# A change to a kernel

A Trainium2 kernel in Tile. Each change is traced through the code before it is run; then its result is given, and at the end why.

## The inputs

From the reference program:

~~~python
D_MODEL = 1024
BATCH = 1
SEQ = 256
DEPTH = 2
GRID_W = 64
CTX_LEN = 256
EPS = 1e-6
ROPE_THETA = 10000.0
ROT_DIM = 32
Q_BLOCK = 128
DA_HEADS = 6
DA_DIM = ROT_DIM
DA_VDIM = 2 * DA_DIM
DA_W = DA_HEADS * DA_VDIM
MLA_HEADS = 6
MLA_Q_RANK = 256
MLA_KV_RANK = 128
MLA_NOPE = 64
MLA_ROPE = ROT_DIM
MLA_VDIM = 64
MLA_W = MLA_HEADS * MLA_VDIM
HG_HEADS = 4
HG_KDIM = 128
HG_VDIM = 64
HG_CHUNK = 64
HG_KW = HG_HEADS * HG_KDIM
HG_VW = HG_HEADS * HG_VDIM
FORGET_FLOOR = 1e-30
D_MIX = DA_W + MLA_W + HG_VW
D_IN = 3 * DA_W + MLA_Q_RANK + MLA_KV_RANK + MLA_ROPE + 3 * HG_KW + 2 * HG_VW
D_FF = 4 * D_MODEL
N_MOD = 6
kernel_name = 'hybrid_parallel_group_dit_block'
_drawn_inputs = setup_inputs
def setup_inputs(seed: int = 0) -> dict:
    key = jax.random.key(seed)
    ks = jax.random.split(key, 24)
    f32 = jnp.float32
    def nrm(k, shape, scale):
        return jax.random.normal(k, shape, f32) * scale
    return {
        'x': nrm(ks[0], (BATCH, SEQ, D_MODEL), 1.0),
        'c': nrm(ks[1], (BATCH, D_MODEL), 1.0),
        'ctx': nrm(ks[2], (BATCH, CTX_LEN, D_MODEL), 1.0),
        'c_ctx': nrm(ks[3], (D_MODEL,), 1.0),
        'w_mod': nrm(ks[4], (DEPTH, D_MODEL, N_MOD * D_MODEL), 0.5 * D_MODEL ** -0.5),
        'b_mod': nrm(ks[5], (DEPTH, N_MOD * D_MODEL), 0.01),
        'g_mix': 1.0 + nrm(ks[6], (DEPTH, D_MODEL), 0.05),
        'g_mlp': 1.0 + nrm(ks[7], (DEPTH, D_MODEL), 0.05),
        'w_in': nrm(ks[8], (DEPTH, D_MODEL, D_IN), D_MODEL ** -0.5),
        'w_out': nrm(ks[9], (DEPTH, D_MIX, D_MODEL), D_MIX ** -0.5),
        'da_lambda': nrm(ks[10], (DEPTH, 4, DA_DIM), 0.1),
        'da_subln_g': 1.0 + nrm(ks[11], (DEPTH, DA_VDIM), 0.05),
        'mla_g_cq': 1.0 + nrm(ks[12], (DEPTH, MLA_Q_RANK), 0.05),
        'mla_g_ckv': 1.0 + nrm(ks[13], (DEPTH, MLA_KV_RANK), 0.05),
        'mla_w_uq': nrm(ks[14], (DEPTH, MLA_Q_RANK, MLA_HEADS * (MLA_NOPE + MLA_ROPE)), MLA_Q_RANK ** -0.5),
        'mla_w_ukv': nrm(ks[15], (DEPTH, MLA_KV_RANK, MLA_HEADS * (MLA_NOPE + MLA_VDIM)), MLA_KV_RANK ** -0.5),
        'hg_lower_bounds': 1.0 + nrm(ks[16], (2, DEPTH, HG_KW), 0.1),
        'hg_norm_g': 1.0 + nrm(ks[17], (DEPTH, HG_VDIM), 0.05),
        'w_ff1': nrm(ks[18], (DEPTH, D_MODEL, D_FF), D_MODEL ** -0.5),
        'w_ff2': nrm(ks[19], (DEPTH, D_FF, D_MODEL), D_FF ** -0.5),
        'g_final': 1.0 + nrm(ks[20], (D_MODEL,), 0.05),
    }
def setup_inputs(seed=0):
    import zlib
    import numpy as np
    out = dict(_drawn_inputs(seed))
    spreads = {}
    factors = {'g_mix': 3.174,
     'da_lambda': 5.566,
     'da_subln_g': 5.664,
     'mla_g_cq': 8.0,
     'mla_g_ckv': 8.0,
     'hg_lower_bounds': 8.0,
     'hg_norm_g': 8.0}
    for name, (base, spread) in spreads.items():
        noise = np.random.default_rng([zlib.crc32(name.encode()), seed]).standard_normal(out[name].shape)
        drawn = base * np.exp(spread * noise) if base else spread * noise
        out[name] = jnp.asarray(drawn.astype(out[name].dtype))
    for name, factor in factors.items():
        out[name] = (out[name] * factor).astype(out[name].dtype)
    return out
~~~

## The kernel

This version passes the check below. Parts that the changes do not touch are left out, as marked.

~~~python
import math
from contextlib import ExitStack
import numpy as np
import concourse.bass as bass
from concourse import mybir
from concourse._compat import with_exitstack
F32 = mybir.dt.float32
F32R = mybir.dt.float32r
I32 = mybir.dt.int32
U8 = mybir.dt.uint8
AF = mybir.ActivationFunctionType
ALU = mybir.AluOpType
AX = mybir.AxisListType
DM = 1024
NTOK = 512
KT = 8
DEPTH = 2
EPS = 1e-6
MAGIC = float(0x5F3759DF)
C_DAQ, C_DAK, C_DAV, C_CQ, C_CKV, C_KR, C_HQ, C_HZF, C_HZB, C_HV = (
    0, 384, 768, 1152, 1408, 1536, 1568, 2080, 2592, 3104)
def mix(t, m, base, nblk, two):
    p = t.ap[0]
    return bass.AP(t.tensor, t.offset + base, [[p[0], p[1]], [2 * m, nblk], [two, 2], [1, m]])
def mixT(t, m, base, nblk, two):
    p = t.ap[0]
    return bass.AP(t.tensor, t.offset + base, [[p[0], p[1]], [2 * m, nblk], [two, 2], [0, m]])
@with_exitstack
def net(ctx: ExitStack, tc, x, c, cx, c_ctx, w_mod, b_mod, g_mix, g_mlp, w_in, w_out, da_lambda, da_subln_g,
        g_cq, g_ckv, w_uq, w_ukv, hg_lb, hg_norm_g, w_ff1, w_ff2, g_final,
        k_ident, k_rot, k_cos, k_sin, k_krc, k_krs, k_mask, out):
    nc = tc.nc
    V, S, G, PE = nc.vector, nc.scalar, nc.gpsimd, nc.tensor
    const = ctx.enter_context(tc.tile_pool(name="const", bufs=1))
    wp = ctx.enter_context(tc.tile_pool(name="wp", bufs=1))
    ap_ = ctx.enter_context(tc.tile_pool(name="act", bufs=1))
    pp = ctx.enter_context(tc.tile_pool(name="pp", bufs=1, space=bass.MemoryType.PSUM))
    def psum(tag, shape=(128, 512)):
        return pp.tile(list(shape), F32, tag=tag, name=tag, bufs={"mm": 4, "sc": 2, "tp": 2}[tag])
    ident = const.tile([128, 128], F32, name="ident")
    rot = const.tile([128, 128], F32, name="rot")
    cosT = const.tile([128, 256], F32, name="cosT")
# ... lines 43 to 49 stand in the diff
    V.memset(zero28, 0.0)
    comb = const.tile([128, 2], F32, name="comb")
    halves = const.tile([128, 2], F32, name="halves")
    V.memset(halves, 0.0)
    for h in range(2):
        V.memset(halves[64 * h:64 * h + 64, h:h + 1], 1.0)
    xT = const.tile([128, KT, NTOK], F32, name="xT")
    csb = const.tile([128, 2, KT], F32, name="csb")
    scm = const.tile([128, KT, 32], F32, name="scm")
    sctx = ExitStack()
    st_ = sctx.enter_context(tc.tile_pool(name="start", bufs=1))
    vec1 = st_.tile([128, 128], F32, name="vec1")
    vec2 = st_.tile([64, 128], F32, name="vec2")
    vT1 = const.tile([128, 128], F32, name="vT1")
    vT2 = const.tile([128, 34], F32, name="vT2")
    S.dma_start(out=csb[:, 0, :], in_=c[0].rearrange("(p k) -> p k", k=KT))
    S.dma_start(out=csb[:, 1, :], in_=c_ctx.rearrange("(p k) -> p k", k=KT))
    nc.sync.dma_start(out=ident, in_=k_ident)
    warm = const.tile([128, 1], F32, name="warm")
    S.activation(out=warm, in_=zero28[:, 0:1], func=AF.Sigmoid)
    xraw = []
    for t in range(4):
        xr = wp.tile([128, 1024], F32, tag="raw", name="raw", bufs=4)
        nc.sync.dma_start(out=xr, in_=(cx[0] if t < 2 else x[0])[128 * (t % 2):128 * (t % 2) + 128, :])
        xraw.append(xr)
    V.memset(scm, 0.0)
    V.memset(vec2, 0.0)
    G.dma_start(out=vec1[0:96, :], in_=b_mod.rearrange("l (i p) -> (l i) p", p=128))
    G.dma_start(out=vec1[96:112, :], in_=g_mix.rearrange("l (i p) -> (l i) p", p=128))
    G.dma_start(out=vec1[112:128, :], in_=g_mlp.rearrange("l (i p) -> (l i) p", p=128))
    G.dma_start(out=vec2[0:8, :], in_=g_final.rearrange("(i p) -> i p", p=128))
    G.dma_start(out=vec2[8:24, :], in_=hg_lb.rearrange("a l (i p) -> (a l i) p", p=128))
    G.dma_start(out=vec2[24:28, :], in_=g_cq.rearrange("l (i p) -> (l i) p", p=128))
    G.dma_start(out=vec2[28:30, :], in_=g_ckv)
    for hf in range(2):
        G.dma_start(out=vec2[30:32, 64 * hf:64 * hf + 64], in_=da_subln_g)
        G.dma_start(out=vec2[32:34, 64 * hf:64 * hf + 64], in_=hg_norm_g)
    csg = const.tile([128, 2, KT], F32, name="csg")
    S.activation(out=csg, in_=csb, func=AF.Sigmoid)
    V.tensor_mul(out=scm[:, :, 0:2].rearrange("p k r -> p r k"), in0=csg, in1=csb)
    modT = [const.tile([128, 2, 48], F32, name=f"modT{l}") for l in range(DEPTH)]
    Gm = [const.tile([128, 2, 2, KT], F32, name=f"Gm{l}") for l in range(DEPTH)]
    def raw_tile():
        return wp.tile([128, 1024], F32, tag="raw", name="raw", bufs=4)
    low = []
    def wunit(W, r0, ks, ranges):
        n = sum(w for _, w in ranges)
        nk = len(ks)
        raw = raw_tile()[:, 0:nk * n].rearrange("p (k f) -> p k f", k=nk)
        runs = [(0, nk)] if ks == tuple(range(ks[0], ks[0] + nk)) else [(i, i + 1) for i in range(nk)]
        for a, b in runs:
# ... lines 101 to 108 left out
        S.copy(out=wh, in_=raw)
        (low.pop() if low else V).tensor_sub(out=wl, in0=raw, in1=wh.bitcast(F32))
        return wh, wl
    def mm3(ps, lh, ll, rh, rl, start, stop):
        PE.matmul(ps, lh, rh, start=start, stop=False)
        PE.matmul(ps, lh, rl, start=False, stop=False)
        PE.matmul(ps, ll, rh, start=False, stop=stop)
    def lin_fm(W, r0, ranges, nk, rhs, T, evac, shift=None, mid=None, late=None, order=None, fine=False, units=()):
# ... lines 117 to 119 left out
        pss = [psum("mm") for _ in range(nt)]
        if shift:
            sps = psum("sc")
        def with_shift(k0, wh, wl):
            for k in range(per):
                for j, w in enumerate((wh, wl)):
                    PE.matmul(sps[0:32, 0:ncol], shift[:, k0 + k, :], w[:, k, :], start=(k0 + k + j == 0),
                              stop=(k0 + k + j == nk))
        def shift_cols():
            cps = psum("tp")
# ... lines 130 to 132 left out
        for k0 in range(0, nk, per):
# ... lines 134 to 143 left out
            if order and end:
                for n, k in enumerate(ks[:-1]):
                    for i in range(nt):
                        mm3(pss[i][:, 0:T], wh[:, n, 128 * i:128 * i + 128], wl[:, n, 128 * i:128 * i + 128], *rhs(k), False, False)
            for i in range(nt):
                for n, k in enumerate(ks):
# ... lines 150 to 172 left out
    def lin_tm(W, ranges, lhs, tiles, evac, nsel):
        n = sum(w for _, w in ranges)
        pss = {t: psum("mm") for t in tiles}
        for k0 in range(0, KT, 2):
            wh, wl = wunit(W, 0, (k0, k0 + 1), ranges)
            for t in tiles:
                w = nsel(t) if nsel else n
                for k in range(2):
                    a, b = lhs(k0 + k, t)
                    ps = pss[t][:, 0:w]
                    st, sp = k0 + k == 0, k0 + k == KT - 1
                    PE.matmul(ps, a, wh[:, k, 0:w], start=st, stop=False)
# ... lines 185 to 193 left out
        V.tensor_scalar(out=mh, in0=ss, scalar1=1.0 / dim, scalar2=EPS, op0=ALU.mult, op1=ALU.add)
        V.tensor_scalar(out=y.bitcast(I32), in0=mh.bitcast(I32), scalar1=-0.5, scalar2=MAGIC, op0=ALU.mult, op1=ALU.add)
# ... lines 196 to 200 left out
    def rows_to_bcast(ps, rstd, n):
        for i in range(n):
            dg = ap_.tile([128, 128], F32, tag="dg", name="dg", bufs=2)
            V.tensor_copy(out=dg, in_=rstd[:, i:i + 1].to_broadcast([128, 128]))
            PE.transpose(ps[:, 128 * i:128 * i + 128], dg, ident)
    def stats(accs, n):
        ps = psum("tp")
        for i in range(n):
            for j, a in enumerate(accs):
# ... lines 210 to 213 left out
    def sq_update(k, T0):
        T = NTOK - T0
        q = ap_.tile([128, 512], F32, tag="nacc" if k == 0 else "ntmp", name="nsq", bufs=1 if k == 0 else 2)
        S.activation(out=q[:, 0:T], in_=xT[:, k, T0:], func=AF.Square)
# ... lines 218 to 228 left out
    class Norm:
# ... lines 230 to 234 left out
        def shift(self):
            src = modT[self.l][:, :, self.sh0:self.sh0 + KT].rearrange("p r k -> p k r")
            if self.T0:
                a, b = self.hh[:, :, 254:256], self.hl[:, :, 254:256]
                S.copy(out=a, in_=src)
# ... lines 240 to 242 left out
            S.copy(out=a[:, :, 4:32], in_=zero28.unsqueeze(1).to_broadcast([128, KT, 28]))
            S.copy(out=a[:, :, 0:2], in_=src)
# ... lines 245 to 263 left out
        def bcast(self):
            n = (NTOK - self.T0) // 128
            ps = psum("tp")
            rows_to_bcast(ps, self.rstd, n)
            self.bc = ap_.tile([128, 512], F32, tag="nacc", name="bc", bufs=1)
            S.copy(out=self.bc[:, 0:128 * n], in_=ps[:, 0:128 * n])
        def apply(self, ps, c):
            T = NTOK - self.T0
# ... lines 272 to 278 left out
        def full(self, k):
            T0, T = self.T0, NTOK - self.T0
            t = ap_.tile([128, 512], F32, tag="ntmp", name="nt", bufs=2)
            for r, a, b in self.streams:
                g, sh = Gm[self.l][:, self.which, r, k:k + 1], modT[self.l][:, r, self.sh0 + k:self.sh0 + k + 1]
                ts, hh = t[:, a - T0:b - T0], self.hh[:, k, a:b]
                if r or T0:
                    S.activation(out=ts, in_=xT[:, k, a:b], func=AF.Copy, scale=g)
                    G.tensor_mul(out=ts, in0=ts, in1=self.bc[:, a - T0:b - T0])
# ... lines 288 to 315 left out
    def mod_group(l, g):
        started.append(1)
        ps = psum("mm")
# ... lines 319 to 329 left out
        V.tensor_copy(out=sb, in_=ps)
        tp = psum("tp")
# ... lines 332 to 346 left out
    def mod_beside(l):
        room = big_tile("room").bitcast(F32)
        for sub in range(6):
# ... lines 350 to 360 left out
            ps = psum("sc")
            for r in range(2):
                for hf in range(2):
                    j = 32 * (2 * r + hf)
                    PE.matmul(ps[j:j + 32, :], ones[:, 0:32], acc[r][:, 512 * hf:512 * hf + 512], start=True, stop=True,
                              tile_position=(0, j))
# ... lines 367 to 369 left out
            tp = psum("tp")
# ... lines 371 to 385 left out
    xss = st_.tile([128, 4], F32, name="xss")
    for t in range(4):
        xsq = st_.tile([128, 1024], F32, tag="xsq", name="xsq", bufs=2)
        S.activation(out=xsq, in_=xraw[t], func=AF.Square, accum_out=xss[:, t:t + 1])
        for hf in range(2):
            tp = psum("tp")
# ... lines 392 to 395 left out
    tp = psum("tp")
    PE.transpose(tp[:, 0:128], vec1, ident)
    V.tensor_copy(out=vT1, in_=tp[:, 0:128])
    N0 = Norm(0, 0, 0, big_tile("hh"), big_tile("hl"))
    N0.rstd = rstd_small(xss, 4, DM)
    N0.bcast()
    mps = psum("sc")
    wm = w_mod[0].rearrange("(p k) (s f) -> p k s f", k=KT, s=6)
    def first_part(n):
        for k in range(KT):
            raw = st_.tile([128, 2, 256], F32, tag="mraw", name="mraw", bufs=24)
            nc.sync.dma_start(out=raw, in_=wm[:, k, 0:2, 256 * n:256 * n + 256])
            for j in range(4):
                PE.matmul(mps[32 * j:32 * j + 32, 128 * n:128 * n + 128], scm[:, k, :],
                          raw[:, j // 2, 128 * (j % 2):128 * (j % 2) + 128], start=(k == 0), stop=(k == KT - 1))
        yield
        sb = st_.tile([128, 128], F32, tag="psb", name="psb", bufs=2)
        V.tensor_copy(out=sb, in_=mps[:, 128 * n:128 * n + 128])
        yield
        tp = psum("tp")
        PE.transpose(tp[:, 0:128], sb, ident)
        tv = tp[:, 0:128].rearrange("p (s j q) -> p q s j", s=2, j=2)
        bv = vT1[:, 0:16].rearrange("p (s k) -> p s k", s=2)
        ks = slice(2 * n, 2 * n + 2)
        for r in range(2):
            mv = modT[0][:, r, 0:16].rearrange("p (s k) -> p s k", s=2)
            V.tensor_add(out=mv[:, :, ks], in0=tv[:, r], in1=bv[:, :, ks])
            V.scalar_tensor_tensor(out=Gm[0][:, 0, r, ks], in0=mv[:, 1, ks], scalar=1.0,
                                   in1=vT1[:, 96 + 2 * n:98 + 2 * n], op0=ALU.add, op1=ALU.mult)
        for k in range(2 * n, 2 * n + 2):
            N0.full(k)
    first_ev, zunits, zr = [], [], [(C_HZF, 256), (C_HZB, 256)]
    zgen = lin_fm(w_in[0], 0, zr, KT, N0.parts, 512, lambda i, ps: first_ev[0](i, ps), fine=True, units=zunits)
    parts = [first_part(n) for n in range(4)]
    def zunit():
        zunits.append(wunit(w_in[0], 0, (2 * len(zunits), 2 * len(zunits) + 1), zr))
    def zsteps(n):
        for _ in range(n):
            next(zgen)
    next(parts[0])
    next(parts[0])
    zunit()
    drain(parts[0])
    for n in range(1, 4):
        zsteps(1)
        next(parts[n])
        next(parts[n])
        zunit()
        zsteps(1)
        drain(parts[n])
        zsteps(2)
    tp = psum("tp")
    PE.transpose(tp[:, 0:64], vec2, ident[0:64, 0:64])
    V.tensor_copy(out=vT2, in_=tp[:, 0:34])
    V.tensor_scalar(out=vT2[:, 24:28], in0=vT2[:, 24:28], scalar1=96 ** -0.5, scalar2=None, op0=ALU.mult)
# ... lines 451 to 457 stand in the diff
    lb1 = const.tile([128, 2, 4], F32, name="lb1")
    oml = const.tile([128, 2, 4], F32, name="oml")
    lam_init = [0.8 - 0.6 * math.exp(-0.3 * l) for l in range(DEPTH)]
    def lambdas_and_bounds(pool):
        lamv = pool.tile([128, DEPTH, 4, 32], F32, name="lamv")
        lp = pool.tile([128, DEPTH, 2, 32], F32, name="lp")
        ls = pool.tile([128, DEPTH, 2], F32, name="ls")
        lbt = pool.tile([128, 2, 2, 4], F32, name="lbt")
        lbm = pool.tile([128, 2, 4], F32, name="lbm")
        G.dma_start(out=lamv, in_=da_lambda.partition_broadcast(128))
        lv = lamv.rearrange("p l (a b) d -> p l a b d", b=2)
        V.tensor_mul(out=lp, in0=lv[:, :, :, 0, :], in1=lv[:, :, :, 1, :])
        V.tensor_reduce(out=ls, in_=lp, axis=AX.X, op=ALU.add)
        S.activation(out=ls, in_=ls, func=AF.Exp)
        V.tensor_sub(out=neglam, in0=ls[:, :, 1], in1=ls[:, :, 0])
        for l in range(DEPTH):
            V.tensor_scalar(out=neglam[:, l:l + 1], in0=neglam[:, l:l + 1], scalar1=-lam_init[l], scalar2=None, op0=ALU.add)
            V.tensor_scalar(out=vT2[:, 30 + l:31 + l], in0=vT2[:, 30 + l:31 + l], scalar1=1.0 - lam_init[l], scalar2=None,
                            op0=ALU.mult)
        lbv = vT2[:, 8:24].rearrange("p (a l h) -> p a l h", a=2, l=2)
        V.tensor_max(out=lbm, in0=lbv[:, :, 0, :], in1=lbv[:, :, 1, :])
        for l in range(2):
            V.tensor_sub(out=lbt[:, :, l, :], in0=lbv[:, :, l, :], in1=lbm)
        S.activation(out=lbt, in_=lbt, func=AF.Exp)
        V.tensor_add(out=lbm, in0=lbt[:, :, 0, :], in1=lbt[:, :, 1, :])
        V.reciprocal(out=lbm, in_=lbm)
        for l in range(2):
            V.tensor_mul(out=lbt[:, :, l, :], in0=lbt[:, :, l, :], in1=lbm)
        V.tensor_add(out=lb1, in0=lbt[:, :, 0, :], in1=lbt[:, :, 1, :])
        V.tensor_sub(out=lb1, in0=lb1, in1=lbt[:, :, 0, :])
        V.tensor_scalar(out=oml, in0=lb1, scalar1=-1.0, scalar2=1.0, op0=ALU.mult, op1=ALU.add)
    sctx.close()
    def fill(n=1):
        while n > 0 and fillers:
            try:
                next(fillers[0])
                n -= 1
            except StopIteration:
                fillers.pop(0)
    def fill_end():
        if fillers and started:
            while started and fillers:
                fill(1)
    def fill_all():
        while fillers:
            fill(1)
    def layer(l):
        last = l == DEPTH - 1
        T0q = 256 if last else 0
        Tq = NTOK - T0q
        qtiles = [2, 3] if last else [0, 1, 2, 3]
# ... lines 509 to 511 left out
        lp_ = lctx.enter_context(tc.tile_pool(name=f"ly{l}", bufs=1))
        dap = lctx.enter_context(tc.tile_pool(name=f"da{l}", bufs=1))
        hp = hctx.enter_context(tc.tile_pool(name=f"hg{l}", bufs=1))
# ... lines 515 to 526 left out
        def pump(gs, n):
            for _ in range(n):
                while gs and not step(gs[0]):
                    gs.pop(0)
        Fg = [hp.tile([128, 2, 2, 2, 2, 128], F32, name=f"Fg{g}") for g in range(2)]
        KE = [hp.tile([128, 2, 2, 2, 2, 128], F32, name=f"KE{g}") for g in range(2)]
        prs = [1] if last else [0, 1]
        pr0, qt0 = prs[0], qtiles[0]
        hq = [hp.tile([128, len(prs), 2, 2, 128], F32, name=f"hq{g}") for g in range(2)]
        hv = hp.tile([128, 4, 256], F32, name="hv")
        gt = hp.tile([128, nq, 256], F32, name="gt")
        obuf = lp_.tile([128, nq, 256], F32, name="obuf") if last else raw_tile().rearrange("p (t f) -> p t f", t=4)
        def ev_z(d, g):
            def ev(i, ps, sp=None):
                h = 2 * g + i
                fo = Fg[g][:, :, d, :, i, :]
                ko = KE[g][:, :, d, :, i, :]
                if sp is None:
                    pv = ps.rearrange("p (r c t) -> p r c t", r=2, c=2)
                    S.activation(out=fo, in_=pv, func=AF.Sigmoid)
                    S.activation(out=ko, in_=pv, func=AF.Sigmoid, scale=-1.0)
                else:
                    t, c = NA.apply(ps, sp)
                    pv = t.rearrange("p (r c t) -> p r c t", r=2, c=2)
                    for r in range(2):
                        V.tensor_scalar(out=pv[:, 1 - r], in0=pv[:, 1 - r], scalar1=c[:, r:r + 1], scalar2=None, op0=ALU.add)
                    S.activation(out=fo, in_=pv, func=AF.Sigmoid)
                    S.activation(out=ko, in_=pv, func=AF.Sigmoid, scale=-1.0)
                if l:
                    V.tensor_scalar(out=fo, in0=fo, scalar1=oml[:, d, h:h + 1], scalar2=lb1[:, d, h:h + 1],
                                    op0=ALU.mult, op1=ALU.add)
                    (V if sp is None else G).tensor_scalar(out=ko, in0=ko, scalar1=oml[:, d, h:h + 1], scalar2=None,
                                                           op0=ALU.mult)
                V.tensor_scalar(out=fo, in0=fo, scalar1=1e-30, scalar2=None, op0=ALU.max)
            return ev
        def ev_first(i, ps, sp=None):
            ev_z(i // 2, 0)(i % 2, ps, sp)
        def ev_hq(g):
            def ev(i, ps):
                S.copy(out=hq[g][:, :, :, i, :], in_=ps.rearrange("p (r c t) -> p r c t", c=2, t=128))
            return ev
        def ev_hv(t, ps):
            S.copy(out=hv[:, t, :], in_=ps[:, 0:256])
            if t in qtiles:
                S.activation(out=gt[:, t - qt0, :], in_=ps[:, 256:512], func=AF.Sigmoid)
                V.tensor_mul(out=gt[:, t - qt0, :], in0=gt[:, t - qt0, :], in1=ps[:, 256:512])
        hgs = {}
        D = 512
        def hg_intra(g, pr):
            withq = pr in prs
# ... lines 577 to 621 stand in the diff
                    qm = mix(QP[:], m, D, 4 * nb, m - D)
                    V.tensor_mul(out=qm, in0=qm, in1=mixT(fc, m, D + m, 4 * nb, -D - m))
                fa = fc.rearrange("p d h (b t m) -> p (d h b) t m", t=2, m=m)
                V.tensor_mul(out=fa[:, :, 0, 0], in0=fa[:, :, 0, 0], in1=fa[:, :, 1, 0])
# ... lines 626 to 632 stand in the diff
            up = psum("sc", (128, 2, 4, 64))
            for d in range(2):
                cs = [d] if pr == 1 else [0, 1]
                tp = psum("tp", (128, 4, 128))
# ... lines 637 to 643 stand in the diff
                    for h in range(2):
                        hd = 2 * g + h
                        PE.matmul(up[:, d, 2 * c + h, :], kt[:, 2 * c + h, :], hv[:, 2 * pr + c, 64 * hd:64 * hd + 64],
                                  start=True, stop=True)
            def push(d, c, Sp):
                Sn = hp.tile([128, 2, 64], F32, tag=f"S{d}", name=f"S{d}", bufs=4)
                u = up[:, d, 2 * c:2 * c + 2, :]
                if Sp is None:
                    V.tensor_copy(out=Sn, in_=u)
                else:
                    V.tensor_mul(out=Sn, in0=Sp, in1=Fg[g][:, pr, d, c, :, 0:1].to_broadcast([128, 2, 64]))
                    V.tensor_add(out=Sn, in0=u, in1=Sn)
                return Sn
            Sfm, Sbm = push(0, 0, Sf), push(1, 1, Sb)
            Sout = (push(0, 1, Sfm), push(1, 0, Sbm)) if pr == 0 else None
            yield
            if pr in prs:
                QP, AT = hgs[g, pr]["QP"], hgs[g, pr]["AT"]
                op = psum("sc", (128, 2, 2, 64))
                for c in range(2):
                    for h in range(2):
                        hd = 2 * g + h
                        terms = [(AT[:, 2 * c + h, :], hv[:, 2 * pr + c, 64 * hd:64 * hd + 64])]
                        a, b = (Sf, Sbm) if c == 0 else (Sfm, Sb)
                        if a is not None:
                            terms.append((QP[:, 0, 2 * c + h, :], a[:, h, :]))
                        if b is not None:
                            terms.append((QP[:, 1, 2 * c + h, :], b[:, h, :]))
                        for i, (x1, x2) in enumerate(terms):
                            PE.matmul(op[:, c, h, :], x1, x2, start=(i == 0), stop=(i == len(terms) - 1))
                S.copy(out=obuf[:, 2 * (pr - pr0):2 * (pr - pr0) + 2, 128 * g:128 * g + 128], in_=op.rearrange("p c h e -> p c (h e)"))
                yield
# ... lines 676 to 682 stand in the diff
            r = rstd_small(ss, 8, 64)
            V.tensor_mul(out=o, in0=o, in1=r.unsqueeze(2).to_broadcast([128, 8, 64]))
            V.tensor_mul(out=o, in0=o, in1=gt[:, 2 * (pr - pr0):2 * (pr - pr0) + 2, :].rearrange("p c (h e) -> p (c h) e", h=4))
        have = set()
        def hg_gen():
            for g in range(2):
                while g and "g1" not in have:
                    yield
                yield from hg_intra(g, 0)
                while "hv" not in have:
                    yield
                S0 = yield from hg_inter(g, 0, (None, None))
                if g and not last:
                    hg_gate(0)
                    yield
                yield from hg_intra(g, 1)
                yield from hg_inter(g, 1, S0)
            hg_gate(1)
            yield
        dav = dap.tile([128, 4, 384], F32, name="dav")
        krt = lp_.tile([128, 4, 32], F32, name="krt")
        def ev_dav(t, ps):
            S.copy(out=dav[:, t, :], in_=ps[:, 0:384])
            if t < 2:
                V.tensor_copy(out=krt[:, t, :], in_=ps[:, 384:416])
            else:
                i = t - 2
                ks = dap.tile([128, 32], F32, tag="ks", name="ks", bufs=2)
                V.tensor_copy(out=ks, in_=ps[:, 384:416])
                kv = ks.rearrange("p (a b f) -> p a b f", a=2, b=2)
                sv = krs[:, i, :].rearrange("p (a b f) -> p a b f", a=2, b=2)
                t2 = dap.tile([128, 2, 2, 8], F32, tag="kt2", name="kt2", bufs=2)
                for b in range(2):
                    V.tensor_mul(out=t2[:, :, b, :], in0=kv[:, :, 1 - b, :], in1=sv[:, :, b, :])
                V.tensor_mul(out=ks, in0=ks, in1=krc[:, i, :])
                V.tensor_add(out=krt[:, t, :], in0=ks, in1=t2.rearrange("p a b f -> p (a b f)"))
        def rope_evac(dst, ps, n, scale=1.0):
            if n > 256:
                S.activation(out=dst[:, 0:n - 256], in_=ps[:, 0:n - 256], func=AF.Copy, scale=scale)
            xr = dap.tile([128, 256], F32, tag="rx", name="rx", bufs=1)
            S.activation(out=xr, in_=ps[:, n - 256:n], func=AF.Copy, scale=scale)
            rp = psum("tp")
            PE.matmul(rp[:, 0:256], rot, xr, start=True, stop=True)
            V.tensor_mul(out=dst[:, n - 256:n], in0=rp[:, 0:256], in1=sinT)
            V.tensor_mul(out=xr, in0=xr, in1=cosT)
            V.tensor_add(out=dst[:, n - 256:n], in0=dst[:, n - 256:n], in1=xr)
        dsc = 32 ** -0.5
        DT = []
        daqk, dsplit, dstage = [], {}, {}
        def da_split(p):
            r = []
            for t, n, tag in zip(daqk[p], (Tq, 512), ("fz", "ntmp")):
                h = ap_.tile([128, 512], F32R, tag=tag, name="dah", bufs=2)[:, 0:n]
                b = t.bitcast(F32R)
                S.copy(out=h, in_=t)
                V.tensor_sub(out=b, in0=t, in1=h.bitcast(F32))
                r.append((h, b))
            dsplit[p] = r
        def da_stage(p, h):
            (qh, ql), (kh, kl) = dsplit[p]
            pool = dap if last else DT[0]
            Q3 = pool.tile([96, 2, Tq], F32R, tag="Q3", name="Q3", bufs=2)
            K3 = pool.tile([96, 2, 512], F32R, tag="K3", name="K3", bufs=2)
            for q, T, parts in ((nc.sync, Q3, (qh, ql, qh)), (G, K3, (kh, kh, kl))):
                for i, src in enumerate(parts):
# ... lines 748 to 753 left out
        def spread(f, n, ft):
            F = ft[:, 0:64 * n].rearrange("p (n e) -> p n e", e=64)
            V.tensor_copy(out=F, in_=f.unsqueeze(2).to_broadcast([128, n, 64]))
            ps = psum("tp")
# ... lines 758 to 760 left out
        def turned(P, nk, pool, tag, cp):
            tp = psum("tp")
# ... lines 763 to 767 left out
        def da_step(p, h, qi, qt, res):
# ... lines 769 to 773 left out
            def A():
# ... lines 775 to 778 left out
                nb = DT[0].tile([128, 2], F32, tag="nb", name="nb", bufs=3)
# ... lines 780 to 782 left out
                for cc in range(2):
                    ps = psum("mm")
                    PE.matmul(ps[:, 0:W], Q3[:, cc, q0:q0 + 128], K3[:, cc, 0:W], start=True, stop=True)
                    V.tensor_reduce(out=nb[:, cc:cc + 1], in_=ps[:, 0:W], axis=AX.X, op=ALU.max, negate=True)
                    pss.append(ps)
                P = []
                for cc, sm in ((1, s1), (0, s0)):
                    pt = ptile(cc)
                    S.activation(out=pt[:, 0:W], in_=pss[cc][:, 0:W], func=AF.Exp, bias=nb[:, cc:cc + 1], accum_out=sm)
                    P.append(pt)
# ... lines 793 to 797 left out
            def B():
                s.PT = turned(s.P, nk, DT[0], "PT", S.copy)
            s.A, s.B = A, B
            return s
        def da_post(p, o, sm):
            n = 2 * nq
            sq = ptile("f")
            S.activation(out=sq[:, 0:Tq], in_=o, func=AF.Square)
            ss = psum("tp")
            for i in range(nq):
                PE.matmul(ss[:, 2 * i:2 * i + 2], sq[:, 128 * i:128 * i + 128], halves, start=True, stop=True)
# ... lines 809 to 814 left out
        def turn_y(k, o, sm, gain=None):
# ... lines 816 to 818 left out
            if gain is None:
                S.copy(out=yh, in_=o)
# ... lines 821 to 824 left out
        def da_steps():
            for p in range(3):
                res = {}
                for h in range(2):
                    for qi, qt in enumerate(qtiles):
# ... lines 830 to 841 left out
        def emit_y(k, src, gain):
            tp = psum("tp")
            for i, qt in enumerate(qtiles):
# ... lines 845 to 848 left out
        streams = [(0, 256, 512)] if last else [(1, 0, 256), (0, 256, 512)]
        def ev_res(gofs, k0, sq):
            def ev(i, ps):
# ... lines 852 to 856 left out
                if sq:
                    sq_update(k, T0q)
            return ev
        def proj_out(k0, nk, ncol, sq):
            rhs_y = lambda k: (ydst['h'][:, k0 + k, T0q:], ydst['l'][:, k0 + k, T0q:])
            order = {8: ((0, 1), (3, 4), (6, 7), (5, 2)), 6: ((0, 1), (3, 4), (5, 2)), 2: None}[nk]
            for cc in range(DM // ncol):
                yield from lin_fm(w_out[l], 128 * k0, [(ncol * cc, ncol)], nk, rhs_y, Tq, ev_res(16, ncol // 128 * cc, sq),
                                  order=order)
        hgq, daq = [], []
        RH = (4 if last else 4) / 12288
# ... lines 868 to 876 left out
        def ev_cq(i, ps):
            S.copy(out=cq[i][:, 0:Tq], in_=ps)
        def ev_ckv(i, ps):
            S.copy(out=ckv, in_=ps)
# ... lines 881 to 884 left out
        def norm_latents():
            sq = ap_.tile([128, 512], F32, tag="ntmp", name="lsq", bufs=2)
            S.activation(out=sq, in_=ckv, func=AF.Square)
            r = rstd_small(stats([sq], 4), 4, 128)
            bc = psum("tp")
# ... lines 890 to 895 left out
            bc = psum("tp")
# ... lines 897 to 901 left out
        def do_pair(p):
# ... lines 903 to 906 left out
            daqk.append((qT, kT))
            if p == 0:
                da_split(0)
                if last:
# ... lines 911 to 916 left out
        if l == 0:
            first_ev.append(ev_first)
# ... lines 919 to 923 left out
        hgq.append(hg_gen())
# ... lines 925 to 940 left out
        mp = mctx.enter_context(tc.tile_pool(name=f"mla{l}", bufs=1))
        DT.append(mctx.enter_context(tc.tile_pool(name=f"dt{l}", bufs=1)))
        if not last:
# ... lines 944 to 949 left out
        if last:
# ... lines 951 to 955 left out
        for i in range(2):
            raw = raw_tile()[:, 0:576]
            nc.sync.dma_start(out=raw, in_=w_uq[l, 128 * i:128 * i + 128, :])
            S.copy(out=uqh[:, i, :], in_=raw)
# ... lines 960 to 962 left out
        S.copy(out=ukh, in_=raw)
        V.tensor_sub(out=ukl, in0=raw, in1=ukh.bitcast(F32))
        ckh = mp.tile([128, 512], F32R, name="ckh")
        ckl = mp.tile([128, 512], F32R, name="ckl")
        S.copy(out=ckh, in_=ckv)
        V.tensor_sub(out=ckl, in0=ckv, in1=ckh.bitcast(F32))
        cqh = mp.tile([128, 2, Tq], F32R, name="cqh")
        cql = []
        for i in range(2):
            cql.append(lp_.tile([128, 512], F32R, tag="lat", name="cql", bufs=3))
            S.copy(out=cqh[:, i, 0:Tq], in_=cq[i][:, 0:Tq])
# ... lines 974 to 976 left out
        if last:
# ... lines 978 to 980 left out
        else:
# ... lines 982 to 985 left out
            def ptile(cc):
                turns[cc].append(turns[cc].pop(0))
                return turns[cc][0]
        kp = psum("sc")
        for t in range(4):
            PE.matmul(kp[64:96, 128 * t:128 * t + 128], krt[:, t, :], ident, start=True, stop=True, tile_position=(0, 64))
        NKB = 2
        kbufs = [mp.tile([96, 512], F32, name="mk0"), lp_.tile([128, 512], F32, tag="lat", name="mk1", bufs=3)[0:96, :]]
        for kb in kbufs:
            S.copy(out=kb[64:96, :], in_=kp[64:96, :])
        def mla_head(hd, n):
            kb = kbufs[n % NKB]
            ps = psum("mm")
            mm3(ps[0:64, :], ukh[:, 128 * hd:128 * hd + 64], ukl[:, 128 * hd:128 * hd + 64], ckh, ckl, True, True)
            S.copy(out=kb[0:64, :], in_=ps[0:64, :])
            ps = psum("mm")
# ... lines 1002 to 1005 left out
            S.copy(out=qb[:, 0:Tq], in_=ps[0:96, 0:Tq])
            x0 = Tq - 256
            rp = psum("tp")
            PE.matmul(rp[64:96, 0:256], rot[64:96, 64:96], qb[64:96, x0:Tq], start=True, stop=True, tile_position=(64, 64))
            t2 = mp.tile([96, 256], F32, tag="mt2", name="mt2", bufs=2)
            V.tensor_mul(out=t2[64:96, :], in0=rp[64:96, 0:256], in1=sinT[64:96, :])
            G.tensor_mul(out=qb[64:96, x0:Tq], in0=qb[64:96, x0:Tq], in1=cosT[64:96, :])
            G.tensor_add(out=qb[64:96, x0:Tq], in0=qb[64:96, x0:Tq], in1=t2[64:96, :])
# ... lines 1014 to 1018 left out
        for t in range(4):
            ps = psum("mm")
# ... lines 1021 to 1025 left out
            S.copy(out=mv[:, t, :], in_=ps[:, 0:384])
        def mla_step(p, h, qi, qt, res):
# ... lines 1028 to 1032 left out
            def A():
# ... lines 1034 to 1037 left out
                nb = mp.tile([128, 1], F32, tag="mnb", name="mnb", bufs=3)
                ps = psum("sc")
                PE.matmul(ps[:, 0:W], qb[:, q0:q0 + 128], kb[:, 0:W], start=True, stop=True)
                V.tensor_reduce(out=nb, in_=ps[:, 0:W], axis=AX.X, op=ALU.max, negate=True)
                s.P = mp.tile([128, 512], F32, tag="mP", name="mP", bufs=2)
                S.activation(out=s.P[:, 0:W], in_=ps[:, 0:W], func=AF.Exp, bias=nb, accum_out=res["s"][:, qi, h:h + 1])
            def B():
                s.PT = turned(s.P, nk, mp, "mPT", S.copy if (last and qi or qi == 0) else V.tensor_copy)
            def C():
                d = s.mate
                op = psum("sc")
                for j in range(nk):
                    js = slice(128 * j, 128 * j + 128)
                    for PT, v, c, r in ((d.PT, dav, 2 * p + 1 - h, 1 - h), (s.PT, mv, hd, h)):
                        PE.matmul(op[64 * r:64 * r + 64, 0:128], v[:, j, 64 * c:64 * c + 64], PT[:, js], start=(j == 0),
                                  stop=(j == nk - 1), tile_position=(0, 64 * r))
                for r, o in ((1 - h, d.res["o"]), (h, res["o"])):
                    S.copy(out=o[64 * r:64 * r + 64, q0:q0 + 128], in_=op[64 * r:64 * r + 64, 0:128])
            s.A, s.B, s.C = A, B, C
            return s
        def mla_steps():
            order = [1, 0, 3, 2, 5, 4]
            for p in range(3):
                res = {}
                for h in (1, 0):
                    for qi, qt in enumerate(qtiles):
# ... lines 1064 to 1080 left out
        beside = [proj_out(6, 2, 256, False)] if last else []
        final = proj_out(0, 6 if last else KT, 512, True)
# ... lines 1083 to 1105 left out
        if last:
            low.extend([G] * 3)
# ... lines 1108 to 1113 left out
        with tc.tile_pool(name=f"mlp{l}", bufs=1) as fp:
            NM = Norm(l, 1, T0q, fp.tile([128, KT, 512], F32R, name="mhh"), fp.tile([128, KT, 512], F32R, name="mhl"))
            drain(final)
            beside = None if last else mod_beside(1)
# ... lines 1118 to 1121 left out
            for grp in range(2):
                hid = {}
                def ev_ff(j0):
                    def ev(i, ps, sp=None):
                        a = fp.tile([128, Tq], F32R, tag="fa", name="fa", bufs=16)
                        b = fp.tile([128, Tq], F32R, tag="fb", name="fb", bufs=16)
                        if sp is None:
# ... lines 1129 to 1136 left out
                        S.copy(out=a[:, 0:Tq], in_=t[:, 0:Tq])
# ... lines 1138 to 1140 left out
                if grp == 0:
                    drain(NM.first(w_ff1[l], [(0, 512)], ev_ff(0), not last))
                for cc in range(0 if grp else 2, 8):
                    ev = ev_ff(2 * cc)
                    if last:
# ... lines 1146 to 1150 left out
                for cc in range(4):
                    g = lin_fm(w_ff2[l], 2048 * grp, [(256 * cc, 256)], 16, rhs_f, Tq, ev_res(40, 2 * cc, grp == 1))
                    if last and grp and cc == 3:
                        step(g)
                        step(g)
                        obs = [fp.tile([128, 1024], F32, name=f"ob{t}") for t in range(2)]
                        final_rows(range(6), obs)
                    run(g)
            if beside:
                drain(beside)
            if last:
                final_norm(obs)
    turned_x = {}
    def final_rows(ks, obs):
        for k in ks:
            S.activation(out=xT[:, k, 256:], in_=xT[:, k, 256:], func=AF.Copy, scale=vT2[:, k:k + 1])
        for t in range(2):
            for k in ks:
                h = t, k // 4
                if h not in turned_x:
                    turned_x[h] = psum("mm" if k // 4 else "sc")
                PE.transpose(turned_x[h][:, 128 * (k % 4):128 * (k % 4) + 128], xT[:, k, 256 + 128 * t:384 + 128 * t], ident)
        if ks[0] == 0:
            for t in range(2):
                (V.tensor_copy, S.copy)[t](out=obs[t][:, 0:512], in_=turned_x[t, 0])
    def final_norm(obs):
        ss = stats([acc_state["a"], acc_state["b"]], 2)
        r = rstd_small(ss, 2, DM)
        final_rows(range(6, 8), obs)
        for t, q in enumerate((nc.sync, nc.scalar)):
            V.tensor_scalar(out=obs[t][:, 0:512], in0=obs[t][:, 0:512], scalar1=r[:, t:t + 1], scalar2=None, op0=ALU.mult)
            S.activation(out=obs[t][:, 512:1024], in_=turned_x[t, 1], func=AF.Copy, scale=r[:, t:t + 1])
            for hf in range(2):
                q.dma_start(out=out[0, 128 * t:128 * t + 128, 512 * hf:512 * hf + 512], in_=obs[t][:, 512 * hf:512 * hf + 512])
    fillers += [mod_group(0, 1), mod_group(0, 2)]
    layer(0)
    fill_all()
    layer(1)
def constants():
    f32 = np.float32
    pos = np.arange(256)
    inv = (f32(10000.0) ** (-np.arange(8, dtype=f32) / f32(8))).astype(f32)
    ang = np.stack([(pos // 64).astype(f32)[:, None] * inv, (pos % 64).astype(f32)[:, None] * inv], axis=1)
    cos, sin = np.cos(ang).astype(f32), np.sin(ang).astype(f32)
    cos32 = np.repeat(cos[:, :, None, :], 2, axis=2).reshape(256, 32)
    sin32 = np.repeat(sin[:, :, None, :], 2, axis=2).reshape(256, 32)
    sgn = np.concatenate([np.stack([-sin, sin], axis=2).reshape(256, 32)], axis=0)
    R = np.zeros((128, 128), f32)
    for b in range(4):
        for a in range(2):
            for f in range(8):
                i1 = 32 * b + 16 * a + f
                i2 = i1 + 8
                R[i2, i1] = -1.0
# ... lines 1205 to 1212 stand in the diff
        "k_cos": np.tile(cos32.T, (4, 1)).copy(),
        "k_sin": np.tile(sin32.T, (4, 1)).copy(),
        "k_krc": cos32.reshape(2, 128, 32).transpose(1, 0, 2).copy(),
        "k_krs": sgn.reshape(2, 128, 32).transpose(1, 0, 2).copy(),
        "k_mask": np.stack(masks, axis=1).astype(f32),
    }
_INS = ['x', 'c', 'ctx', 'c_ctx', 'w_mod', 'b_mod', 'g_mix', 'g_mlp', 'w_in', 'w_out', 'da_lambda', 'da_subln_g',
        'mla_g_cq', 'mla_g_ckv', 'mla_w_uq', 'mla_w_ukv', 'hg_lower_bounds', 'hg_norm_g', 'w_ff1', 'w_ff2', 'g_final']
_OUTS = [((1, 256, 1024), 'float32')]
def kernel(**inputs):
    import numpy as _np
    import concourse.bacc as _bacc
    import concourse.tile as _tile
    from concourse import mybir as _mybir
    from concourse.bass_utils import run_bass_kernel_spmd as _run
    nc = _bacc.Bacc("TRN2", target_bir_lowering=False, num_devices=1)
    arrays, args = {}, []
    consts = constants()
    for name in _INS + list(consts):
        a = _np.ascontiguousarray(inputs[name] if name in inputs else consts[name])
        arrays[f"in_{name}_dram"] = a
        args.append(nc.dram_tensor(f"in_{name}_dram", a.shape, _mybir.dt.from_np(a.dtype), kind="ExternalInput").ap())
    for i, (shape, dtype) in enumerate(_OUTS):
        dt = _mybir.dt.from_np(_np.dtype(dtype))
        args.append(nc.dram_tensor(f"out_{i}_dram", shape, dt, kind="ExternalOutput").ap())
    with _tile.TileContext(nc) as tc:
        net(tc, *args)
    r = _run(nc, [arrays], core_ids=[0])
    got = tuple(r.results[0][f"out_{i}_dram"] for i in range(len(_OUTS)))
    return got[0]
~~~

## The check

Each version is built for the chip and then run in the instruction-level simulator with its race detector on. The run must end, and the outputs must be finite and agree with the reference within bounds. A version can fail by a data race, a semaphore race, a deadlock, NaN or inf, wrong values, a read of memory that it has not written, or a refusal by the build. The simulator fills memory that was never written with NaN and refuses most reads of bytes that still belong to an earlier tile. Tile gives a tile its slot at its first write; tiles of one tag take their slots in the order in which the code first writes them, while other ready work may be reordered; a deadlock over slots is found when the kernel is built.

## Change 1, to the kernel above

~~~diff
--- before.py
+++ after.py
@@ -43,7 +43,7 @@
     sinT = const.tile([128, 256], F32, name="sinT")
     krc = const.tile([128, 2, 32], F32, name="krc")
     krs = const.tile([128, 2, 32], F32, name="krs")
-    masks = const.tile([128, 5, 128], U8, name="masks")
+    masks = const.tile([128, 6, 128], U8, name="masks")
     ones = const.tile([128, 128], F32, name="ones")
     V.memset(ones, 1.0)
     zero28 = const.tile([128, 28], F32, name="zero28")
@@ -451,7 +451,7 @@
     V.tensor_add(out=comb, in0=ident[:, 0:2], in1=ident[:, 2:4])
     for tl, src in ((rot, k_rot), (cosT, k_cos), (sinT, k_sin), (krc, k_krc), (krs, k_krs)):
         nc.sync.dma_start(out=tl, in_=src)
-    maskf = st_.tile([128, 5, 128], F32, name="maskf")
+    maskf = st_.tile([128, 6, 128], F32, name="maskf")
     nc.sync.dma_start(out=maskf, in_=k_mask)
     G.tensor_copy(out=masks, in_=maskf)
     neglam = const.tile([128, DEPTH], F32, name="neglam")
@@ -577,45 +577,54 @@
             fc = Fg[g][:, pr].rearrange("p d c h t -> p d (c h) t")
             kc = KE[g][:, pr].rearrange("p d c h t -> p d (c h) t")
             hgs[g, pr] = st = {}
+            pend = []
+            def blocks(near):
+                ps = psum("sc", (128, 2, 4, 32))
+                for n, (kk, qq) in enumerate(pend):
+                    for h in range(4):
+                        for j in range(0, 128, 32):
+                            PE.matmul(ps[j:j + 32, n, h, :], kk[:, h, j:j + 32], qq(h, j), start=True, stop=True,
+                                      tile_position=(0, j))
+                for n in range(2):
+                    if near[n] is None:
+                        S.copy(out=NR, in_=ps[:, n])
+                    else:
+                        V.copy_predicated(out=NR, mask=masks[:, near[n], 0:32].unsqueeze(1).to_broadcast([128, 4, 32]),
+                                          data=ps[:, n])
+                pend.clear()
             if withq:
                 qc = hq[g][:, pr - pr0].rearrange("p c h t -> p (c h) t")
                 st["QP"] = QP = hp.tile([128, 2, 4, 128], F32, tag="QP", name="QP", bufs=2)
-                st["AT"] = AT = hp.tile([128, 4, 128], F32, tag="AT", name="AT", bufs=2)
-                kd = hp.tile([128, 4, 128], F32, tag="Kt", name="kd", bufs=2)
+                NR = hp.tile([128, 4, 32], F32, tag="NR", name="NR", bufs=1)
+                kd = hp.tile([128, 4, 128], F32, tag="Kt", name="kd", bufs=3)
                 V.tensor_add(out=kd, in0=kc[:, 0], in1=kc[:, 1])
                 V.tensor_mul(out=QP, in0=fc, in1=qc.unsqueeze(1).to_broadcast([128, 2, 4, 128]))
-                ps = psum("sc", (128, 4, 128))
-                for h in range(4):
-                    PE.matmul(ps[:, h, :], kd[:, h, :], qc[:, h, :], start=True, stop=True)
-                S.copy(out=AT, in_=ps)
+                pend.append((kd, lambda h, j: qc[:, h, j:j + 32]))
                 psb = None
                 yield
             for lv, m in enumerate((1, 2, 4, 8, 16, 32, 64)):
                 nb = 64 // m
                 if withq:
                     if m <= 16:
-                        Kt = hp.tile([128, 4, 128], F32, tag="Kt", name="Kt", bufs=2)
+                        Kt = hp.tile([128, 4, 128], F32, tag="Kt", name="Kt", bufs=3)
                         S.copy(out=Kt.rearrange("p h (b t m) -> p (h b) t m", t=2, m=m), in_=mix(kc, m, 0, 4 * nb, m + D))
-                    if m <= 8:
-                        ps = psum("sc", (128, 4, 128))
-                        for h in range(4):
-                            PE.matmul(ps[:, h, :], Kt[:, h, :], mix(QP[:], m, 128 * h + D, nb, m - D), start=True, stop=True)
-                        V.copy_predicated(out=AT, mask=masks[:, lv, :].unsqueeze(1).to_broadcast([128, 4, 128]), data=ps)
+                        if m in (2, 8):
+                            Qt = hp.tile([128, 4, 128], F32, tag="Kt", name="Qt", bufs=3)
+                            S.copy(out=Qt.rearrange("p h (b t m) -> p (h b) t m", t=2, m=m),
+                                   in_=mix(QP[:], m, D, 4 * nb, m - D))
+                            pend.append((Kt, lambda h, j, Qt=Qt: Qt[:, h, j:j + 32]))
+                        else:
+                            pend.append((Kt, lambda h, j, m=m: mix(QP[:], m, 128 * h + D + j, 16 // m, m - D)))
+                            blocks([None, 0] if m == 1 else [lv - 1, lv])
                     else:
-                        if m == 16:
+                        if m == 32:
                             psb = psum("sc", (128, 4, 128))
                         for h in range(4):
-                            if m == 16:
-                                for j in range(0, 128, 32):
-                                    PE.matmul(psb[j:j + 32, h, j:j + 32], Kt[:, h, j:j + 32],
-                                              mix(QP[:], m, 128 * h + D + j, 1, m - D), start=True, stop=True,
-                                              tile_position=(0, j))
-                            else:
-                                for j in range(0, 128, 2 * m):
-                                    PE.matmul(psb[j:j + m, h, j + m:j + 2 * m], kc[:, 0, h, j:j + m],
-                                              QP[:, 0, h, j + m:j + 2 * m], start=True, stop=True, tile_position=(0, j))
-                                    PE.matmul(psb[j + m:j + 2 * m, h, j:j + m], kc[:, 1, h, j + m:j + 2 * m],
-                                              QP[:, 1, h, j:j + m], start=True, stop=True, tile_position=(0, j + m))
+                            for j in range(0, 128, 2 * m):
+                                PE.matmul(psb[j:j + m, h, j + m:j + 2 * m], kc[:, 0, h, j:j + m],
+                                          QP[:, 0, h, j + m:j + 2 * m], start=True, stop=True, tile_position=(0, j))
+                                PE.matmul(psb[j + m:j + 2 * m, h, j:j + m], kc[:, 1, h, j + m:j + 2 * m],
+                                          QP[:, 1, h, j:j + m], start=True, stop=True, tile_position=(0, j + m))
                 km = mix(kc, m, 0, 4 * nb, m + D)
                 V.tensor_mul(out=km, in0=km, in1=mixT(fc, m, m, 4 * nb, D - m))
                 if withq:
@@ -626,7 +635,10 @@
                 if m < 16 or not withq:
                     yield
             if withq:
-                V.copy_predicated(out=AT, mask=masks[:, 4, :].unsqueeze(1).to_broadcast([128, 4, 128]), data=psb)
+                st["AT"] = AT = hp.tile([128, 4, 128], F32, tag="AT", name="AT", bufs=1 if last else 2)
+                for j in range(0, 128, 32):
+                    G.tensor_copy(out=AT[j:j + 32, :, j:j + 32], in_=NR[j:j + 32])
+                V.copy_predicated(out=AT, mask=masks[:, 5, :].unsqueeze(1).to_broadcast([128, 4, 128]), data=psb)
                 yield
         def hg_inter(g, pr, Sin):
             Sf, Sb = Sin
@@ -637,7 +649,7 @@
                 for c in cs:
                     for h in range(2):
                         PE.transpose(tp[:, 2 * c + h, :], KE[g][:, pr, d, c, h, :], ident)
-                kt = hp.tile([128, 4, 128], F32, tag="Kt", name="ktok", bufs=2)
+                kt = hp.tile([128, 4, 128], F32, tag="Kt", name="ktok", bufs=3)
                 sl = slice(2 * cs[0], 2 * cs[-1] + 2)
                 S.copy(out=kt[:, sl, :], in_=tp[:, sl, :])
                 for c in cs:
@@ -676,7 +688,7 @@
             return Sout
         def hg_gate(pr):
             o = obuf[:, 2 * (pr - pr0):2 * (pr - pr0) + 2, :].rearrange("p c (h e) -> p (c h) e", h=4)
-            sq = hp.tile([128, 8, 64], F32, tag="Kt", name="osq", bufs=2)
+            sq = hp.tile([128, 8, 64], F32, tag="Kt", name="osq", bufs=3)
             ss = hp.tile([128, 8], F32, tag="oss", name="oss", bufs=2)
             S.activation(out=sq, in_=o, func=AF.Square)
             V.tensor_reduce(out=ss, in_=sq, axis=AX.X, op=ALU.add)
@@ -1205,8 +1217,9 @@
                 R[i1, i2] = 1.0
     s = np.arange(128)[:, None]
     t = np.arange(128)[None, :]
-    masks = [((s // (2 * m) == t // (2 * m)) & (s // m != t // m)) for m in (1, 2, 4, 8)]
-    masks.append(s // 16 != t // 16)
+    r = s % 32
+    masks = [((r // (2 * m) == t // (2 * m)) & (r // m != t // m)) for m in (1, 2, 4, 8, 16)]
+    masks.append(s // 32 != t // 32)
     return {
         "k_ident": np.eye(128, dtype=f32),
         "k_rot": R,
~~~

### Trace

1. Hunks in order.
- `masks` (SBUF, U8) grows from 5 to 6 planes.
- `maskf` (pool `st_`) grows from 5 to 6 planes; the DMA from `k_mask` and the GpSimd copy follow.
- `hg_intra`: new `pend`, `blocks`, PSUM tile `psum("sc", (128, 2, 4, 32))`, SBUF tile `NR` [128, 4, 32], new `Qt` under tag `Kt`. Tag `Kt` goes from 2 to 3 slots. The `kd` matmuls and `S.copy(out=AT, in_=ps)` are removed. `psb` is now taken at m == 32.
- Tail of `hg_intra`: `AT` is created here, `bufs=1 if last else 2`, written by four GpSimd copies and one `copy_predicated` with plane 5.
- `ktok` and `osq`: tag `Kt`, `bufs=3`.
- `constants`: five planes built from `r = s % 32`, a sixth `s // 32 != t // 32`.

2. Shapes of the masks. The list has 5 + 1 = 6 planes, and `np.stack(masks, axis=1)` gives [128, 6, 128], equal to `maskf` and `masks`. `blocks` uses planes 0 (m = 1), 1 and 2 (m = 4, lv = 2), 3 and 4 (m = 16, lv = 4). Plane index equals lv of the level that it selects. In columns 0:32, plane 0 on partition 33 has r = 1 and is true at t = 0 only, the partner inside the diagonal block. The indices agree.

3. `pend` by hand. Before the loop: `pend = [kd]`. m = 1 appends `Kt`, `blocks([None, 0])` runs two entries and clears. m = 2 appends (`Kt`, `Qt`). m = 4 appends and runs. m = 8 and m = 16 repeat this. Each call has exactly two entries, matching `range(2)`. Is the deferred level computed from stale or updated data? At m = 2, `S.copy(out=Kt...)` and `S.copy(out=Qt...)` stand before `V.tensor_mul(out=km...)` and `V.tensor_mul(out=qm...)`, so both are snapshots taken before the in-place update. At m = 1, 4, 16 `blocks` is traced before the update of `QP`, so its direct `mix(QP[:], ...)` read is ordered ahead of it by Tile's read-before-write tracking. The moving pattern has `16 // m` blocks × 2 × m = 32 columns from base `128 * h + D + j`, the same columns as the slice j:j+32 of the old 128-wide pattern.

4. Slots of tag `Kt`, 3 slots. First writes: `kd` (1 live), `Kt` m=1 (2 live), both read by the first `blocks`. `Kt` m=2 takes the third slot, `Qt` m=2 waits on `kd`, whose readers are already traced; `Kt` m=4 waits on `Kt` m=1. Three tiles are live at the m = 4 call, and again at m = 16 (`Kt` 8, `Qt` 8, `Kt` 16). `ktok` and `osq` are written by `hg_inter` and `hg_gate`, which `hg_gen` runs in sequence after `hg_intra`. The peak is 3 of 3, with no cycle inside the tag.

5. PSUM in `blocks`. The tile is 2 × 4 × 32 × 4 B = 1 KiB per partition, inside one bank. For n in 0..1, h in 0..3, j in 0, 32, 64, 96 the outputs `ps[j:j + 32, n, h, :]` cover all 128 partitions and all 256 columns. Every matmul has `start=True, stop=True`; the Trainium skill, "PSUM — Partial Sum Buffer", states that such a start clears bits and leaves data, so earlier blocks survive. All use row position 0 with differing column tiles, which that page allows in one bank. The readers `S.copy(out=NR...)` and `V.copy_predicated(out=NR...)` are ordered through `NR` and the bank tracker. `psb` is held across no `yield` now: `if m < 16 or not withq` is false at 32 and 64.

6. `NR`. The first call does `S.copy(out=NR, in_=ps[:, 0])`, a write of the whole tile, before any predicated write. With one slot, the next `NR` waits for the four GpSimd reads, which are traced earlier. Its readers `G.tensor_copy(out=AT[j:j + 32, :, j:j + 32], in_=NR[j:j + 32])` have SBUF operands only and start at the same partition, legal for GpSimd; they read nothing that the previous GpSimd copy wrote.

7. `psb` coverage. m = 32: j = 0 writes [0:32, 32:64] and [32:64, 0:32]; j = 64 writes [64:96, 96:128] and [96:128, 64:96]. m = 64 writes [0:64, 64:128] and [64:128, 0:64]. That is 4 + 8 = 12 off-diagonal 32 × 32 blocks per h. The four diagonal blocks were written by the removed `if m == 16:` branch, `psb[j:j + 32, h, j:j + 32]`. No line of the new code writes them. The operand `data=psb` of `V.copy_predicated(out=AT, mask=masks[:, 5, :]..., data=psb)` names all [128, 4, 128] elements, so it includes `psb[0:32, 0, 0:32]`. Plane 5 is false there, so those values would not reach `AT`, but the mask is a separate operand and the data access pattern still spans these bytes. Who owns them? Tag `sc` has 2 slots, used already by `mps` and by the `blocks` tiles, which write columns 0:256 on all partitions; `psb[0:32, 0, 0:32]` is columns 0:32. Those bytes last belonged to an earlier `sc` tile. This is a read of bytes that `psb` never wrote, the kind the simulator refuses. It is met at the tail of the first call with `withq` true, layer 0, g = 0, pr = 0, on every schedule.

8. `AT` before the same instruction. The GpSimd copies write only the four diagonal blocks; the full `S.copy(out=AT, in_=ps)` is gone. The predicated copy supplies the other twelve blocks under plane 5, so the union covers `AT` in value. If the predicated write counts as a read of its destination, the off-diagonal bytes of `AT` are also unwritten at that instruction; the Trainium skill does not say. Either reading points to the same instruction and the same class of fault as step 7.

9. `AT` slots. In the last layer `prs = [1]`: `AT` of (g=0, pr=1) is read in `hg_inter(0, 1)` before `hg_intra(1, 1)` writes the next one, so one slot suffices. Layer 0 keeps two.

10. Space. Per partition in pool `hg`: `Kt` +2048 B, `NR` +512 B, `AT` −2048 B in the last layer; `masks` +128 B, `maskf` +512 B. The total cannot be formed, because several allocations are in lines left out. A refusal for space in layer 0 remains possible and is unshown.

11. Weighing. Masks, pairing, slots and `blocks` coverage close, and the arithmetic would be right. A build refusal for space would come first but is only possible. The read of the unwritten diagonal blocks of `psb` through `data=psb` follows from printed lines on every schedule. The build is expected to succeed and the simulator to stop at that `copy_predicated` in layer 0 for a read of another tile's bytes.

Verdict before the run: it reads memory that it has not written, or goes out of bounds (chance of passing: 17 in 100).

### Result

The version read memory that it had not written, or went out of bounds.

~~~text
RuntimeError: Attempt to read data for psum tensor sc_941 (id: 30) accessed memory that's potentially conflicting with
  - sc_217 (line 39, id: 11)
  - sc_838 (line 39, id: 28)
~~~

## Trying a fix

Step 7 found it: sc_941 (id 30) is the tile being read, likely psb; sc_217 (id 11) and sc_838 (id 28) are earlier owners of the slot. A repair can keep the unwritten diagonal blocks out of the read. Plain strip copies also spare step 8's predicated write into AT.

~~~diff
--- before.py
+++ after.py
@@ -639,5 +639,7 @@
                 for j in range(0, 128, 32):
                     G.tensor_copy(out=AT[j:j + 32, :, j:j + 32], in_=NR[j:j + 32])
-                V.copy_predicated(out=AT, mask=masks[:, 5, :].unsqueeze(1).to_broadcast([128, 4, 128]), data=psb)
+                    for a, b in ((0, j), (j + 32, 128)):
+                        if a < b:
+                            V.tensor_copy(out=AT[j:j + 32, :, a:b], in_=psb[j:j + 32, :, a:b])
                 yield
         def hg_inter(g, pr, Sin):
~~~

Six strips read exactly the twelve off-diagonal blocks per head that the m = 32 and m = 64 matmuls write, and with the four GpSimd copies they fill all of AT. No tile or slot is added, and the build already passed. Plane 5 becomes unused but stays valid. Later faults that the stop hid, such as a slot conflict or wrong values in the last layer, remain the main risk; the recounted masks and operand snapshots make that modest. Chance of passing: 84 in 100.

The patched version passed the check.

The pass confirms that with `psb` read only in the six strips no refusal remains, and that the values agree; it was not run on a chip. It does not show which call had stopped, or whether a predicated write reads `AT`. This cures the fault and adds no ordering device. It gives up the masked merge: plane 5 of `masks`, `maskf` and `constants` is still built and loaded but never used, and could be removed.

## Why change 1 failed

The rule comes from the check: the simulator refuses most reads of bytes that still belong to an earlier tile, and a false mask does not narrow what `data=psb` names. In the original kernel the `if m == 16:` matmuls into `psb[j:j + 32, h, j:j + 32]` protected the same whole-tile read.

Likely only the checker objects (not run on a chip): `s // 32 != t // 32` is false on those blocks, and the Trainium skill, "PSUM — Partial Sum Buffer", says unwritten bytes keep old data and stay readable.

The trace in hindsight. Step 7 decided it, and step 3's account of the snapshots holds, since the patched version's values agree.

The result settles the space doubt of step 10, which rested on left-out allocations: the build succeeded. Step 7 placed the stop at layer 0, g = 0, pr = 0; the message does not print the call, so that stays likely. The doubt of step 8, whether the predicated write reads unwritten `AT`, stays open, because the message reports a PSUM read. The patched version does not have that exposure: plain copies on GpSimd and VectorE write all 16 blocks of `AT` per `h`.

To carry over. When a change removes or redirects writes that fill part of a tile, recount the written blocks against the full access pattern of each later reader. The simulator refuses a `copy_predicated` whose `data` spans unwritten blocks that still belong to an earlier tile, even where the mask is false.
